# A change to a kernel

A Trainium2 kernel in Tile for eight cores. Each change is traced through the code before it is run; then its result is given, and at the end why.

## The inputs

From the reference program:

~~~python
D_MODEL = 1024
BATCH = 1
SEQ = 1024
DEPTH = 2
GRID_W = 64
CTX_LEN = 256
HEAD_DIM = 64
A_HEADS = 6
A_KV_HEADS = 2
A_GROUP = A_HEADS // A_KV_HEADS
WINDOW = 128
B_HEADS = 4
B_QK_DIM = 32
B_V_DIM = 2 * B_QK_DIM
C_HEADS = 6
C_Q_RANK = 256
C_KV_RANK = 128
C_NOPE = 64
C_ROPE = 32
C_V = 64
MIX_WIDTH = A_HEADS * HEAD_DIM + B_HEADS * B_V_DIM + C_HEADS * C_V
D_FF = 2816
Q_BLOCK = 128
ROPE_BASE = 10000.0
NORM_EPS = 1e-6
NEG_INF = -1e30
A_SCALE = HEAD_DIM ** -0.5
B_SCALE = B_QK_DIM ** -0.5
C_SCALE = (C_NOPE + C_ROPE) ** -0.5
IN_SPLITS = (A_HEADS * HEAD_DIM, A_KV_HEADS * HEAD_DIM, A_KV_HEADS * HEAD_DIM,
             B_HEADS * 2 * B_QK_DIM, B_HEADS * 2 * B_QK_DIM, B_HEADS * B_V_DIM,
             C_Q_RANK, C_KV_RANK, C_ROPE)
D_IN = (A_HEADS * HEAD_DIM + 2 * A_KV_HEADS * HEAD_DIM + 2 * B_HEADS * 2 * B_QK_DIM
        + B_HEADS * B_V_DIM + C_Q_RANK + C_KV_RANK + C_ROPE)
kernel_name = "hybrid_dit_parallel_head_groups"
~~~

The reference program's inputs, by name, type and shape, before any split over the cores:

~~~text
x: bfloat16 [1, 1024, 1024]
c: bfloat16 [1, 1024]
ctx: bfloat16 [1, 256, 1024]
c_ctx: bfloat16 [1024]
w_ada: bfloat16 [2, 1024, 6144]
b_ada: bfloat16 [2, 6144]
g_pre_mix: bfloat16 [2, 1024]
g_post_mix: bfloat16 [2, 1024]
w_in: bfloat16 [2, 1024, 1824]
win_sink: bfloat16 [2, 6]
diff_lambda_q1: bfloat16 [2, 32]
diff_lambda_k1: bfloat16 [2, 32]
diff_lambda_q2: bfloat16 [2, 32]
diff_lambda_k2: bfloat16 [2, 32]
diff_sub_norm: bfloat16 [2, 64]
mla_q_norm: bfloat16 [2, 256]
mla_w_q_up: bfloat16 [2, 256, 576]
mla_kv_norm: bfloat16 [2, 128]
mla_w_kv_up: bfloat16 [2, 128, 768]
w_out: bfloat16 [2, 1024, 1024]
g_pre_ffn: bfloat16 [2, 1024]
g_post_ffn: bfloat16 [2, 1024]
w_gate: bfloat16 [2, 1024, 2816]
w_up: bfloat16 [2, 1024, 2816]
w_down: bfloat16 [2, 2816, 1024]
~~~

## The kernel

This version passes the check below. Parts that the changes do not touch are left out, as marked.

~~~python
import math
import ml_dtypes
import numpy as np
import concourse.bass as bass
from concourse import mybir
from concourse.libnrt import PhysicalAddress, get_dma_mask_from_physical, logical_to_physical_core_id
from concourse.kernels.custom_comms.mesh import tile_mesh_allgather_device
BF = mybir.dt.bfloat16
F32 = mybir.dt.float32
AF = mybir.ActivationFunctionType
ALU = mybir.AluOpType
AX = mybir.AxisListType
GROUPS = [list(range(8))]
EPS = 1e-6
NEG = -1e30
SA = 64 ** -0.5
# ... lines 17 to 22 stand in the diff
def _const_tables():
    def angles(pos, r):
        f = 10000.0 ** (-np.arange(0, r, 2, dtype=np.float64) / r)
        return pos[:, None] * f[None, :]
    n = np.arange(1024)
    row, col = (n // 64).astype(np.float64), (n % 64).astype(np.float64)
    def table(dim):
        half = dim // 2
        out = np.zeros((dim, 1024))
        for hi, pos in enumerate((row, col)):
# ... lines 33 to 37 left out
    angA = np.concatenate([a64, a64], 0)
    angB = np.concatenate([a32] * 4, 0)
    angC = np.zeros((128, 1024))
    angC[64:96] = a32
    tabs = np.zeros((8, 128, 6, T), np.float32)
    for r in range(8):
        sl = slice(r * 128, (r + 1) * 128)
        for i, a in enumerate((angA, angB, angC)):
            tabs[r, :, 2 * i, :128] = np.cos(a[:, sl])
            tabs[r, :, 2 * i + 1, :128] = np.sin(a[:, sl])
            tabs[r, :, 2 * i, 128:] = 1.0
    masks = np.zeros((8, 128, 2, 128), np.float32)
    q, k = np.arange(128)[:, None], np.arange(128)[None, :]
    for r in range(8):
        masks[r, :, 0] = np.where(k >= q, 0.0, NEG) if r > 0 else NEG
        masks[r, :, 1] = np.where(k <= q, 0.0, NEG) if r < 7 else NEG
    def rot(dim, total):
        half = dim // 2
        quarter = half // 2
        m = np.zeros((total, total), np.float32)
# ... lines 58 to 62 left out
    ident = np.eye(128, dtype=np.float32)
# ... lines 64 to 67 left out
    def add(name, m):
# ... lines 69 to 72 left out
    for g in range(2):
        z = np.zeros((128, 1), np.float32)
        add(f"IA{g}", np.concatenate([ident[:, 64 * g:64 * g + 64], z], 1))
        add(f"RA{g}", np.concatenate([rA[:, 64 * g:64 * g + 64], z], 1))
    for g in range(2):
        for nm, m in (("I", ident), ("R", rB)):
            o = np.zeros((128, 97), np.float32)
            o[:, 0:32] = m[:, 64 * g:64 * g + 32]
            o[:, 64:96] = m[:, 64 * g + 32:64 * g + 64]
            add(f"{nm}B{g}", o)
    mC = np.zeros((128, 96), np.float32)
    mC[64:96, 64:96] = rB[64:96, 64:96]
    iC = np.zeros((128, 96), np.float32)
    iC[:96] = np.eye(96)
    add("IC", iC)
    add("RC", mC)
    for nm, m in (("IR", ident), ("RR", rB)):
        o = np.zeros((128, 33), np.float32)
# ... lines 91 to 97 stand in the diff
    ones[:, 3] = EPS
    return tabs, masks.astype(ml_dtypes.bfloat16), mats, off, ones
def kernel(tc, ins, outs):
    nc = tc.nc
    out = outs[0]
# ... lines 103 to 111 left out
    def gated(i, on):
        tc.add_manual_dep(i.ins, on.ins.name, SYNC, reason="load order")
    class Bk:
        def __init__(self):
            self.first = None
            self.last = None
    def after(i, prev):
        if prev is not None:
            tc.add_manual_dep(i.ins, prev.ins.name, NOSYNC, reason="psum group order")
    def seq(bk, o, pairs):
        n = len(pairs)
        for k, (l, r) in enumerate(pairs):
            i = nc.tensor.matmul(o, lhsT=l, rhs=r, start=(k == 0), stop=(k == n - 1))
            after(i, bk.last)
            bk.last = i
    def inter(bk, o, l, r, stop):
        i = nc.tensor.matmul(o, lhsT=l, rhs=r, start=bk.first is None, stop=stop, skip_group_check=True)
        if bk.first is None:
            bk.first = i
        else:
            after(i, bk.first)
        return i
    def bc(ap, shape, axis):
        return ap.unsqueeze(axis).to_broadcast(shape)
    with (
        tc.sbuf_pool(name="const", bufs=1) as cst,
        tc.sbuf_pool(name="work", bufs=1) as wk,
        tc.sbuf_pool(name="ring", bufs=5) as ring,
    ):
        def wslot():
            return ring.tile([128, 6144], BF, name="w", tag="w")
        crow = cst.tile([16, 128], BF, name="crow")
        nc.scalar.dma_start(crow[0:8], ins["c"][0].rearrange("(k p) -> k p", p=128))
        nc.scalar.dma_start(crow[8:16], ins["c_ctx"][:].rearrange("(k p) -> k p", p=128))
        mats = cst.tile([128, mats_np.shape[1]], BF, name="mats")
        nc.scalar.dma_start(mats[:, 0:128], mats_d[:, 0:128])
        wa1 = wslot()
        wa1v = wa1[:, 0:2048].rearrange("p (k c) -> p k c", k=8)
        nc.sync.dma_start(wa1v, ins["w_ada"][0, :, bass.ds(pid * 256, 256)].rearrange("(k p) c -> p k c", p=128))
        xrow = wk.tile([128, 1024], BF, name="xrow", tag="Ob")
        nc.sync.dma_start(xrow[:], ins["x"][0])
        cxrow = wk.tile([32, 1024], BF, name="cxrow", tag="OT")
        nc.sync.dma_start(cxrow[:], ins["ctx"][0])
        nc.scalar.dma_start(mats[:, 128:], mats_d[:, 128:])
        brow = cst.tile([96, 128], BF, name="brow")
        nc.scalar.dma_start(brow[:], ins["b_ada"][:].rearrange("l (t p) -> (l t) p", p=128))
        NG = 72
        grow = cst.tile([NG, 128], BF, name="grow")
        for i, nme in enumerate(("g_pre_mix", "g_post_mix", "g_pre_ffn", "g_post_ffn")):
            nc.gpsimd.dma_start(grow[16 * i:16 * i + 16], ins[nme][:].rearrange("l (t p) -> (l t) p", p=128))
# ... lines 162 to 168 stand in the diff
        lam4 = cst.tile([128, 4, 2, 32], BF, name="lam4")
        for i, nme in enumerate(("diff_lambda_q1", "diff_lambda_k1", "diff_lambda_q2", "diff_lambda_k2")):
            nc.gpsimd.dma_start(lam4[:, i], ins[nme][:].partition_broadcast(128))
        sinkb = cst.tile([128, 2, 6], BF, name="sinkb")
        nc.gpsimd.dma_start(sinkb[:], ins["win_sink"][:].partition_broadcast(128))
        dsnb = cst.tile([128, 2, 64], BF, name="dsnb")
        nc.gpsimd.dma_start(dsnb[:], ins["diff_sub_norm"][:].partition_broadcast(128))
        def mat(n, rows=slice(0, 128), cols=None):
            o, w = off[n]
            c = w if cols is None else cols
            return mats[rows, o:o + c]
        ident = mat("ident")
        onesb = cst.tile([128, 128], BF, name="onesb")
# ... lines 182 to 188 stand in the diff
        QC = wk.tile([128, 6, T], BF, name="QC")
        KGA = wk.tile([128, 8, 6, T], BF, name="KGA", tag="KGA")
        KGC = wk.tile([128, 8, 6, T], BF, name="KGC")
        mxA = cst.tile([128, 2, 6, 3], F32, name="mxA")
        Vx = wk.tile([128, 12, 65], BF, name="Vx")
# ... lines 194 to 197 left out
        zeros = [zero(nc.gpsimd, KS), nc.gpsimd.memset(Vx[:], 1.0), nc.gpsimd.memset(Vc[:], 1.0), zero(nc.gpsimd, KGC, slice(96, 128))]
        zero(nc.vector, KGA, slice(96, 128))
        for t in (QA, QB, QC):
            zeros.append(zero(nc.gpsimd, t))
        AD = cst.tile([128, 96, 2], F32, name="AD")
        bT = cst.tile([128, 96], F32, name="bT")
        gT = cst.tile([128, NG], F32, name="gT")
        cs = cst.tile([128, 2, 8], BF, name="cs")
        xT = wk.tile([128, 8, T], F32, name="xT")
        lamv = cst.tile([128, 2], F32, name="lamv")
        dsn = cst.tile([128, 2, 64], F32, name="dsn")
        sinkf = cst.tile([128, 2, 6], F32, name="sinkf")
        nsink = cst.tile([128, 2, 6], F32, name="nsink")
        sinkp = cst.tile([128, 2], F32, name="sinkp")
        nsinkp = cst.tile([128, 2], F32, name="nsinkp")
        coef = cst.tile([128, 2, 6, 8, 2], F32, name="coef")
        ag1 = cst.tile([2, 256], F32, name="ag1")
        ag1g = wk.tile([2, 8, 256], F32, name="ag1g", tag="bigf")
        ag2 = cst.tile([128, 20], F32, name="ag2")
        ag2g = cst.tile([128, 8, 20], F32, name="ag2g")
        def ada_coefs(l, s):
# ... lines 219 to 221 left out
            if s in (0, 3):
                nc.vector.tensor_copy(coef[:, l, s], src)
            else:
                gb = bc(gT[:, g + 8 * l:g + 8 * l + 8], [128, 8, 2], 2)
                if s in (1, 4):
                    nc.vector.scalar_tensor_tensor(out=coef[:, l, s], in0=src, scalar=1.0, in1=gb, op0=ALU.add, op1=ALU.mult)
                else:
                    nc.vector.tensor_tensor(out=coef[:, l, s], in0=src, in1=gb, op=ALU.mult)
        last_exp = [None]
        def rstd(psrc, n, NT, nm):
            r = wk.tile([128, T], F32, name=nm, tag="rstd", bufs=3)
            nc.scalar.activation(r[:, 0:NT], psrc, AF.Ln, bias=eps, scale=1.0 / n)
            last_exp[0] = nc.scalar.activation(r[:, 0:NT], r[:, 0:NT], AF.Exp, scale=-0.5)
            return r
        def colsum(ps, sqs, NT, nm, obufs=1):
            o = ps.tile([128, 512], F32, name=nm, tag="one", bufs=obufs)
            seq(Bk(), o[:, 0:NT], [(onesb[:], s) for s in sqs])
            return o[:, 0:NT]
        KSP = [(0, 2), (2, 3), (5, 3)]
        def split_tt(out, in0, r, NT, op, ksp=KSP):
            for (k0, n) in ksp:
                e = nc.gpsimd if k0 >= 5 else nc.vector
                i1 = bc(r[:, 0:NT], [128, n, NT], 1) if len(r.shape) == 2 else r[:, k0:k0 + n, 0:NT]
                e.tensor_tensor(out=out[:, k0:k0 + n, 0:NT], in0=in0[:, k0:k0 + n, 0:NT], in1=i1, op=op)
        def cf(l, s, k0, n, v, w):
            return coef[:, l, s, k0:k0 + n, v:v + 1].to_broadcast([128, n, w])
        def pre_stats(ps, NT, obufs=1):
            sq = wk.tile([128, 8, T], BF, name="sq", tag="sq")
            for (k0, n) in KSP:
# ... lines 251 to 258 stand in the diff
            if s_sh == 0 and l == 0:
                for ks in ((0, 4), (4, 4)):
                    nc.vector.tensor_tensor(out=tmp[:, ks[0]:ks[0] + 4], in0=xT[:, ks[0]:ks[0] + 4], in1=bc(r[:], [128, 4, T], 1), op=ALU.mult)
            else:
                split_tt(tmp, xT, r[:], NT, ALU.mult)
            if NT > 128:
                nc.gpsimd.tensor_tensor(out=tmp[:, :, 128:T], in0=tmp[:, :, 128:T], in1=cf(l, s_sh + 1, 0, 8, 1, 32), op=ALU.mult)
                nc.gpsimd.tensor_tensor(out=h[:, :, 128:T], in0=tmp[:, :, 128:T], in1=cf(l, s_sh, 0, 8, 1, 32), op=ALU.add)
            for k in range(8):
                if k < 5:
                    nc.vector.tensor_scalar(out=h[:, k, 0:128], in0=tmp[:, k, 0:128], scalar1=coef[:, l, s_sh + 1, k, 0:1], scalar2=coef[:, l, s_sh, k, 0:1], op0=ALU.mult, op1=ALU.add)
                else:
# ... lines 271 to 277 stand in the diff
                e[q] = i
                return i
            B3 = [(0, 3), (3, 3), (6, 2)]
            sq = wk.tile([128, 8, T], BF, name="sq", tag="sq")
            yy = wk.tile([128, 8, T], BF, name="yy", tag="VG")
            xy = wk.tile([128, 8, T], BF, name="xy", tag="KC")
            y = wk.tile([128, 8, T], F32, name="yt", tag="bigf")
            tmp = wk.tile([128, 8, T], F32, name="tmp", tag="tmp")
# ... lines 286 to 294 stand in the diff
                    on("P", nc.tensor.matmul(o[:, n], lhsT=onesb[:], rhs=src[:, k, n], start=k == 0, stop=k == 7, skip_group_check=True))
            def tt(q, out, a, b, op):
                eng = nc.gpsimd if q == "G" else nc.vector
                return on(q, eng.tensor_tensor(out=out, in0=a, in1=b, op=op))
            for b, (k0, m) in enumerate(B3):
                ks = slice(k0, k0 + m)
                a3 = acc[b][:, 0:m * T].rearrange("p (k t) -> p k t", k=m)
                on("A", nc.scalar.activation(sq[:, ks, n], a3[:, :, n], AF.Square))
                tt("D", y[:, ks, 0:128], a3[:, :, 0:128], cf(l, s, k0, m, 0, 128), ALU.mult)
                if NT > 128:
# ... lines 305 to 315 stand in the diff
            summ(s2, yy, 0, 6)
# ... lines 317 to 349 stand in the diff
            nc.tensor.transpose(p[:], crow[:], ident[0:16, 0:16])
            silu_c = nc.scalar.activation(cs[:].rearrange("p v k -> p (v k)"), p[:], AF.Silu)
            pr = ps0.tile([2, 512], F32, name="pr", tag="pr", bufs=2)
            bk_ada = Bk()
            seq(bk_ada, pr[:, 0:256], [(cs[:, :, k], wa1v[:, k]) for k in range(8)])
# ... lines 355 to 361 left out
            mark = cst.tile([2, 2], F32, name="mark")
            sent1 = nc.gpsimd.tensor_copy(mark[:], ag1[:, 0:2])
            for z in zeros:
                after(z, sent1)
            pg = ps0.tile([128, 96], BF, name="pg", tag="pa", bufs=2)
            nc.tensor.transpose(pg[:], brow[:], ident[0:96, 0:96])
# ... lines 368 to 374 stand in the diff
                c0 = (k % 4) * T
                nc.tensor.transpose(px[:, k // 4, c0:c0 + 128], xrow[:, k * 128:(k + 1) * 128], ident)
                nc.tensor.transpose(px[:, k // 4, c0 + 128:c0 + T], cxrow[:, k * 128:(k + 1) * 128], ident[0:32, 0:32])
            for b in range(2):
                nc.vector.tensor_copy(xT[:, 4 * b:4 * b + 4].rearrange("p k t -> p (k t)"), px[:, b, 0:4 * T])
# ... lines 380 to 383 left out
            ada_in = nc.vector.tensor_tensor(out=AD[:, 0:16], in0=pt[:, 0:16], in1=bc(bT[:, 0:16], [128, 16, 2], 2), op=ALU.add)
# ... lines 385 to 387 left out
            nc.vector.tensor_scalar(out=nsink[:], in0=sinkf[:], scalar1=-1.0 / SA, scalar2=None, op0=ALU.mult)
# ... lines 389 to 392 left out
            nc.vector.tensor_scalar(out=nsinkp[:], in0=sinkp[:], scalar1=-1.0 / SA, scalar2=None, op0=ALU.mult)
            lp = cst.tile([128, 2, 2, 32], F32, name="lp")
            ls = cst.tile([128, 2, 2], F32, name="ls")
            for m in range(2):
                after(nc.vector.tensor_tensor(out=lp[:, m], in0=lam4[:, 2 * m], in1=lam4[:, 2 * m + 1], op=ALU.mult), ada_sent)
            nc.vector.tensor_reduce(out=ls[:], in_=lp[:], axis=AX.X, op=ALU.add)
            after(nc.scalar.activation(ls[:], ls[:], AF.Exp), pl)
            nc.vector.tensor_tensor(out=lamv[:], in0=ls[:, 0], in1=ls[:, 1], op=ALU.subtract)
            for l in range(2):
                li = 0.8 - 0.6 * math.exp(-0.3 * l)
                nc.vector.tensor_scalar(out=lamv[:, l:l + 1], in0=lamv[:, l:l + 1], scalar1=li, scalar2=None, op0=ALU.add)
                nc.vector.tensor_scalar(out=dsn[:, l], in0=dsnb[:, l], scalar1=1.0 - li, scalar2=None, op0=ALU.mult)
        def rest_dma(gate):
            wa2 = wslot()
            wa2v = wa2[:, 0:4096].rearrange("p (k c) -> p k c", k=8)
            gated(nc.sync.dma_start(wa2v, ins["w_ada"][0, :, bass.ds(pid * 512 + 2048, 512)].rearrange("(k p) c -> p k c", p=128)), gate)
            wa3 = wslot()
            wa3v = wa3[:, 0:6144].rearrange("p (k c) -> p k c", k=8)
            d = nc.sync.dma_start(wa3v, ins["w_ada"][1, :, bass.ds(pid * 768, 768)].rearrange("(k p) c -> p k c", p=128))
            gated(d, gate)
            return wa2v, wa3v
        def rest_pe(wa2v, wa3v, pr_):
            bk = Bk()
# ... lines 416 to 422 left out
            for (t0, n, j0) in ((16, 4, 0), (48, 6, 4)):
                for v in range(2):
                    nc.vector.tensor_tensor(out=AD[:, t0:t0 + 8 * n, v].rearrange("p (r j) -> p r j", r=8), in0=g4[:, :, j0:j0 + n, v],
                                            in1=bT[:, t0:t0 + 8 * n].rearrange("p (r j) -> p r j", r=8), op=ALU.add)
# ... lines 427 to 430 left out
        for l in range(2):
            NQ = T if l == 0 else 128
            has_ctx = l == 0
# ... lines 434 to 438 left out
            VG = wk.tile([128, 8, 780], BF, name="VG", tag="VG")
            VCG = wk.tile([32, 8, 780], BF, name="VCG", tag="bigf")
            VC = wk.tile([128, 2, 780], BF, name="VC")
            with tc.psum_pool(name=f"p1_{l}", bufs=8, reuse_waits="tile") as ps:
                def one(nm):
                    return ps.tile([128, 512], F32, name=nm, tag="one")
# ... lines 445 to 447 left out
                for k0, n in ((0, 3), (3, 3), (6, 2)):
                    t = wslot()
                    v = t[:, 0:n * 1824].rearrange("p (k c) -> p k c", k=n)
                    for j in range(n):
                        d = nc.sync.dma_start(v[:, j], ins["w_in"][l, (k0 + j) * 128:(k0 + j + 1) * 128])
                        if l == 0 and k0 + j >= 4:
                            gated(d, sent1)
                    wi += [v[:, j] for j in range(n)]
                small = [nc.sync.dma_start(wkv[:], ins["mla_w_kv_up"][l].rearrange("p (h e) -> p h e", h=6))]
# ... lines 457 to 459 left out
                small.append(nc.sync.dma_start(wq[:], ins["mla_w_q_up"][l].rearrange("(k p) c -> p k c", p=128)))
                for d in small:
                    gated(d, sent1 if l == 0 else gate)
                if l == 0:
                    h_next = pre_apply(rs0, l, 0, T)
                    sxx[0] = sxx0
                h = h_next
                def proj(bk, o, c0, n):
                    seq(bk, o, [(wi[k][:, c0:c0 + n], h[:, k]) for k in range(8)])
                def rope(src, tb, rows, n):
                    t1 = wk.tile([128, 3, T], BF, name="t1", tag="t1", bufs=2)
                    t2 = wk.tile([128, 3, T], BF, name="t2", tag="t2", bufs=2)
                    for t, i in ((t1, 2 * tb), (t2, 2 * tb + 1)):
                        nc.vector.tensor_tensor(out=t[rows, 0:n], in0=src, in1=bc(tabs[rows, i], [rows.stop - rows.start, n, T], 1), op=ALU.mult)
# ... lines 474 to 488 left out
                nc.vector.scalar_tensor_tensor(out=ckn[:], in0=pc[:, 0:T], scalar=gT[:, 68 + l:69 + l], in1=rk[:], op0=ALU.mult, op1=ALU.mult)
                kv3 = pk[:, 0:480].rearrange("p (k t) -> p k t", k=3)
                a1, a2 = rope(kv3[:, 0:1], 0, full, 1)
                po = one("poA")
                bk = Bk()
                for g in range(2):
                    seq(bk, po[0:65, g * T:(g + 1) * T], [(mat(f"IA{g}"), a1[:, 0]), (mat(f"RA{g}"), a2[:, 0])])
                nc.scalar.activation(KS[0:65, 0:2], po[0:65, 0:2 * T].rearrange("p (k t) -> p k t", k=2), AF.Identity, bias=onec[0:65, 0:1])
                b1, b2 = rope(kv3[:, 1:3], 1, full, 2)
                for j in range(2):
                    po = one("poB")
                    bk = Bk()
                    for g in range(2):
                        seq(bk, po[0:97, g * T:(g + 1) * T], [(mat(f"IB{g}"), b1[:, j]), (mat(f"RB{g}"), b2[:, j])])
                    nc.scalar.activation(KS[0:97, 2 + 2 * j:4 + 2 * j], po[0:97, 0:2 * T].rearrange("p (k t) -> p k t", k=2), AF.Identity, bias=onec[0:97, 1:2])
                r96 = slice(64, 96)
                c1, c2 = rope(pc[64:96, T:2 * T].unsqueeze(1), 2, r96, 1)
                po = one("poR")
                seq(Bk(), po[64:97, 0:T], [(mat("IR", r96), c1[r96, 0]), (mat("RR", r96), c2[r96, 0])])
                nc.scalar.activation(KS[64:97, 6:12], bc(po[64:97, 0:T], [33, 6, T], 1), AF.Identity, bias=onec[64:97, 2:3])
                for b in range(2):
                    po = one("poN")
                    bk = Bk()
# ... lines 512 to 514 left out
                for V, c0, n in ((Vx, 0, 128), (Vc, 128, 32)):
                    po = one("pv")
                    bk = Bk()
# ... lines 518 to 520 left out
                    po = one("pv2")
                    seq(Bk(), po[0:n, 0:384], [(ckn[:, c0:c0 + n], wkv[:, :, 64:128])])
                    nc.vector.tensor_copy(V[:, 6:12, 0:64], po[0:n, 0:384].rearrange("p (k t) -> p k t", k=6))
                with tc.collective(replica_groups=GROUPS, shared_outs=[KGA[0:97], KGC[0:97], VG[:], VCG[:]], sems=4) as cc:
# ... lines 525 to 528 left out
                    for sem, (o, i, _) in zip(cc.sems, sends):
                        cc.remote_dma_broadcast_einops(o, i, remote_sem=sem, repeat="R p f -> S p R f")
                    for sem, (_, _, a) in zip(cc.sems, sends):
                        cc.wait_inc(sem, 16, acquire=[a])
                pq = one("pqA")
                bk = Bk()
                for j in range(3):
                    proj(bk, pq[:, j * T:(j + 1) * T], 128 * j, 128)
                pqb = one("pqB")
                bk = Bk()
                for j in range(2):
                    proj(bk, pqb[:, j * T:(j + 1) * T], 640 + 128 * j, 128)
                pqc = one("pqC")
                bk = Bk()
# ... lines 543 to 545 left out
                for g in range(2):
                    po = one("poQ")
                    bk = Bk()
# ... lines 549 to 552 left out
                for j in range(2):
                    po = one("poQB")
                    bk = Bk()
# ... lines 556 to 563 left out
            OT = wk.tile([128, 8, T], BF, name="OT", tag="OT")
            left, right = (pid + 7) % 8, (pid + 1) % 8
            KL = wk.tile([128, 2, 2, 128], BF, name="KL")
            VL = wk.tile([128, 2, 130], BF, name="VL")
            KC = wk.tile([128, 12, 256], BF, name="KC", tag="KC")
            for i, e in enumerate((left, right)):
# ... lines 570 to 572 left out
            def v_setup():
                for i, e in enumerate((left, right)):
                    gate = nc.vector.tensor_copy(VL[:, i], VG[:, bass.ds(e, 1), 0:130].rearrange("p o f -> p (o f)"))
                for i in range(4):
                    (nc.gpsimd if i % 2 else nc.vector).tensor_copy(VC[32 * i:32 * i + 32], VCG[:, i::4])
                return gate
# ... lines 579 to 581 left out
            def kloc(b, kv):
                if b == 1:
                    return KS[:, kv, 0:128]
                return KL[:, b // 2, kv]
            def vloc(b, kv):
                if b == 1:
# ... lines 588 to 594 stand in the diff
                    return ps.tile([128, 512], F32, name=nm, tag="one", bufs=NACC)
                if has_ctx:
                    oc = one("oc")
                    ocb = [Bk() for _ in range(4)]
                def ctxmax(Qs, kidx, n, negm_c, col):
# ... lines 600 to 606 left out
                def aug(dst, row, n, nm_x, xcol, nm_c, ccol):
# ... lines 608 to 614 left out
                    if has_ctx:
# ... lines 616 to 623 left out
                xs, full_t = slice(0, 128), slice(0, NQ)
# ... lines 625 to 629 left out
                if has_ctx:
# ... lines 631 to 636 left out
                def max_band(hq):
# ... lines 638 to 640 left out
                    bk = Bk()
# ... lines 642 to 645 left out
                def max_pair(q0, k0, q1, k1, dst):
                    b = unit("bc")
                    seq(Bk(), b[:, 0:256], [(q0, k0)])
                    seq(Bk(), b[:, 256:512], [(q1, k1)])
                    nc.vector.tensor_reduce(out=dst, in_=b[:].rearrange("p (h k) -> p h k", h=2), axis=AX.X, op=ALU.max)
                def max_half(q, K, slot, j, dst):
                    b = unit("bx")
                    seq(Bk(), b[:], [(q, K[:, 4 * j:4 * j + 4, slot, 0:128])])
                    nc.vector.tensor_reduce(out=dst, in_=b[:], axis=AX.X, op=ALU.max)
                def fin(nm, mx):
                    nc.vector.tensor_reduce(out=nm[:], in_=mx, axis=AX.X, op=ALU.max, negate=True)
                def exps(items, scale, nm):
# ... lines 658 to 666 left out
                    def make(ch):
                        def s_part():
                            b = unit("s" + nm)
                            o = 0
                            for pairs, wd, _ in ch:
                                seq(Bk(), b[:, o:o + wd], pairs)
                                o += wd
                            p = wk.tile([128, 512], BF, name="p" + nm, tag="pt", bufs=7)
                            nc.scalar.activation(p[:, 0:o], b[:, 0:o], AF.Exp, scale=scale)
                            def pv_part():
                                oo = 0
                                for _, wd, pv in ch:
# ... lines 679 to 686 left out
                def run_exp(u):
                    pend.append(u())
                    if len(pend) > 2:
                        pend.pop(0)()
# ... lines 691 to 714 left out
                def norm_diff(o0, o1, n, dst):
# ... lines 716 to 718 left out
                    nc.vector.tensor_scalar(out=rec[:, 1, 0:n], in0=rec[:, 1, 0:n], scalar1=lamv[:, l:l + 1], scalar2=None, op0=ALU.mult)
# ... lines 720 to 722 left out
                    nc.vector.tensor_tensor(out=d0[:, 0:n], in0=o0[:, :, 0:64], in1=bc(rec[:, 0, 0:n], [128, n, 64], 2), op=ALU.mult)
                    nc.vector.tensor_tensor(out=d1[:, 0:n], in0=o1[:, :, 0:64], in1=bc(rec[:, 1, 0:n], [128, n, 64], 2), op=ALU.mult)
                    nc.vector.tensor_tensor(out=d0[:, 0:n], in0=d0[:, 0:n], in1=d1[:, 0:n], op=ALU.subtract)
                    nc.vector.tensor_tensor(out=d1[:, 0:n], in0=d0[:, 0:n], in1=d0[:, 0:n], op=ALU.mult)
                    nc.vector.tensor_reduce(out=ss[:, 0:n], in_=d1[:, 0:n], axis=AX.X, op=ALU.add)
                    nc.scalar.activation(ss[:, 0:n], ss[:, 0:n], AF.Ln, bias=eps, scale=1.0 / 64)
                    nc.scalar.activation(ss[:, 0:n], ss[:, 0:n], AF.Exp, scale=-0.5)
                    nc.vector.tensor_tensor(out=d0[:, 0:n], in0=d0[:, 0:n], in1=bc(ss[:, 0:n], [128, n, 64], 2), op=ALU.mult)
                    nc.vector.tensor_tensor(out=dst, in0=d0[:, 0:n], in1=bc(dsn[:, l], [128, n, 64], 1), op=ALU.mult)
                cqn = wk.tile([128, 2, T], BF, name="cqn")
                def cq_norm():
                    sqq = wk.tile([128, 2, T], BF, name="sqq", tag="sqk", bufs=2)
                    nc.scalar.activation(sqq[:], cq[:], AF.Square)
                    so = unit("sqs")
                    seq(Bk(), so[:, 0:T], [(onesb[:], sqq[:, j]) for j in range(2)])
                    rq = rstd(so[:, 0:T], 256, T, "rq")
                    for j in range(2):
                        nc.vector.scalar_tensor_tensor(out=cqn[:, j], in0=cq[:, j], scalar=gT[:, 64 + 2 * l + j:65 + 2 * l + j], in1=rq[:], op0=ALU.mult, op1=ALU.mult)
                cqt = {}
                def cq_up(b):
                    pu = unit("pu")
                    bk = Bk()
# ... lines 745 to 748 left out
                def cq_out(b):
                    c1, c2 = cqt[b]
                    po = unit("poQC")
                    bk = Bk()
# ... lines 753 to 755 left out
                nc.vector.tensor_scalar(out=mxA[:, l, :, 2], in0=nsink[:, l], scalar1=-1.0, scalar2=None, op0=ALU.mult)
# ... lines 757 to 765 left out
                if has_ctx:
# ... lines 767 to 776 left out
                for i, u in enumerate(maxB[:3]):
# ... lines 778 to 781 left out
                oA = one("oA")
                oAb = Bk()
                def pv_x(bk, acc, c, vt, stop):
                    return lambda p, o: inter(bk, acc[:, c:c + 65], p[:, o:o + 128], vt, stop)
                late, turn = [], [None]
                def ordered(i):
                    after(i, turn[0])
                    turn[0] = i
                def pv_ctx(bk, acc, c, vt, stop, ocs):
                    def f(p, o):
                        ordered(inter(bk, acc[:, c:c + 65], p[:, o:o + 128], vt, stop))
                        if has_ctx:
                            for g, cc_ in ocs:
                                late.append(lambda g=g, cc_=cc_: ordered(inter(ocb[g], oc[32 * g:32 * g + 32, cc_ * 65:(cc_ + 1) * 65], p[:, o + 128:o + T], vt, stop)))
# ... lines 796 to 799 left out
                for kv in range(2):
                    for blk in range(3):
# ... lines 802 to 804 left out
                        def pv(p, o, kv=kv, blk=blk):
                            for j in range(3):
                                hq = 3 * kv + j
                                inter(oAb, oA[:, hq * 65:(hq + 1) * 65], p[:, o + j * 128:o + (j + 1) * 128], vloc(blk, kv), False)
                        itA.append((pairs, 384, pv))
                for kv in range(2):
                    for t in range(2):
                        def pv(p, o, kv=kv, t=t):
                            for j in range(3):
                                hq = 3 * kv + j
# ... lines 815 to 820 stand in the diff
                mb = maxB[3:]
                mb.insert(2, lambda: cq_out(1))
                mix(mb, eA)
                fin(nmB, mxB[:])
                if has_ctx:
# ... lines 826 to 841 left out
                oB = [one("oB0"), one("oB1")]
                oBb = [Bk(), Bk()]
# ... lines 844 to 848 left out
                for t in range(2):
                    for m in range(2):
                        for hq in range(4):
                            itB.append(([(KC[:, 2 + hq, 128 * t:128 * t + 128], qb(hq, m, full_t))], NQ, pv_ctx(oBb[m], oB[m], hq * 65, VC[:, t, (2 + hq) * 65:(3 + hq) * 65], t == 1, [(hq, 2 + m)])))
                eB = [lambda u=u: run_exp(u) for u in exps(itB, SB, "B")]
                mix(maxC[3:], eB[:-5])
                fin(nmC, mxC[:])
                if has_ctx:
# ... lines 857 to 863 left out
                oC = one("oC")
                oCb = Bk()
# ... lines 866 to 869 left out
                for t in range(2):
                    for hq in range(6):
                        itC.append(([(KC[:, 6 + hq, 128 * t:128 * t + 128], qc(hq, full_t))], NQ, pv_ctx(oCb, oC, hq * 65, VC[:, t, (6 + hq) * 65:(7 + hq) * 65], t == 1, heads6(hq, 4))))
                oB3 = [o[:, 0:260].rearrange("p (h e) -> p h e", h=4) for o in oB]
                norm_diff(oB3[0], oB3[1], 4, Ob[:, 384:640].rearrange("p (h e) -> p h e", h=4))
                if has_ctx:
# ... lines 876 to 878 left out
                eC = exps(itC, SC, "C")
                for u in eC[:8]:
                    run_exp(u)
                if l == 0:
                    rest_pe(*wa23, unit("ada"))
                def o_trans(ks):
                    pot = ps.tile([128, 1024], BF, name="pot", tag="u", bufs=8 - NACC)
                    n = len(ks)
                    for i, k in enumerate(ks):
# ... lines 888 to 895 stand in the diff
                if has_ctx:
# ... lines 897 to 902 stand in the diff
                        prev = None
                        for c, o in ((0, 0), (1, 128), (2, 192), (4, 320), (5, 448)):
                            i = nc.tensor.transpose(potc[64 * e:64 * e + 64, o:o + 128], Oc[:, c], ident)
                            after(i, prev)
                            prev = i
                        nc.vector.tensor_copy(OT[64 * e:64 * e + 64, :, 128:T], potc[64 * e:64 * e + 64, 0:512].rearrange("p (k t) -> p k t", k=8)[:, :, 32 * e:32 * e + 32])
            if l == 1:
                og = wk.tile([128, 2, 8, 512], BF, name="og", tag="KGA")
                xhi = wk.tile([128, 8, 128], BF, name="xhi", tag="Ob")
                xlo = wk.tile([128, 8, 128], BF, name="xlo", tag="OT")
                xo = wk.tile([128, 1024], BF, name="xo")
                def final_rows(ps, acc, last):
                    sq = wk.tile([128, 8, T], BF, name="sq", tag="sq")
                    y = wk.tile([128, 8, 128], BF, name="yb", tag="hT")
                    xr = [ps.tile([128, 512], F32, name="xr", tag="pgt") for _ in range(2)]
                    yr = [ps.tile([128, 512], F32, name="yr", tag="put") for _ in range(2)]
                    st = ps.tile([128, 512], F32, name="st", tag="one", bufs=1)
                    pe = [last]
# ... lines 921 to 928 left out
                    for b, (k0, n) in enumerate([(0, 3), (3, 3), (6, 2)]):
                        a3 = acc[b][:, 0:n * T].rearrange("p (k t) -> p k t", k=n)[:, :, 0:128]
                        nc.scalar.activation(sq[:, k0:k0 + n, 0:128], a3, AF.Square)
                        nc.vector.tensor_tensor(out=y[:, k0:k0 + n], in0=a3, in1=cf(1, 5, k0, n, 0, 128), op=ALU.mult)
                    for k in range(8):
                        mm(st[:, 0:1], sq[:, k, 0:128], onesb[:, 0:1], k == 0, k == 7)
                        if k in (2, 5, 7):
# ... lines 936 to 968 stand in the diff
                sl = nc.scalar.preload_act_table_set("silu_and_others")
                after(sl, last_exp[0])
                dacc = [ps.tile([128, 512], F32, name="dacc", tag="acc", bufs=3) for _ in range(3)]
                dbk = [Bk() for _ in range(3)]
                for fg in range(11):
                    t = wslot()
# ... lines 975 to 978 left out
                    dl = [nc.sync.dma_start(wg, ins["w_gate"][l, :, f0:f0 + 256].rearrange("(k p) c -> p k c", p=128))]
                    dl.append(nc.sync.dma_start(wu, ins["w_up"][l, :, f0:f0 + 256].rearrange("(k p) c -> p k c", p=128)))
                    dl.append(nc.sync.dma_start(wd, ins["w_down"][l, f0:f0 + 256].rearrange("(k p) c -> p k c", p=128)))
                    if fg < 4:
                        for d in dl:
                            gated(d, gate)
                    pgt = ps.tile([128, 512], F32, name="pgt", tag="pgt")
                    put = ps.tile([128, 512], F32, name="put", tag="put")
                    for (o, w) in ((pgt, wg), (put, wu)):
                        bk = Bk()
                        for j in range(2):
                            seq(bk, o[:, j * NQ:(j + 1) * NQ], [(w[:, k, j * 128:(j + 1) * 128], h[:, k, 0:NQ]) for k in range(8)])
                    sg = wk.tile([128, 2, T], F32, name="sg", tag="sg", bufs=2)
                    at = wk.tile([128, 2, T], BF, name="at", tag="at", bufs=3)
                    si = nc.scalar.activation(sg[:, :, 0:NQ], pgt[:, 0:2 * NQ].rearrange("p (k t) -> p k t", k=2), AF.Silu)
                    after(si, sl)
                    if fg == 10:
                        after(nc.scalar.preload_act_table_set(LNEXP), si)
                    nc.vector.tensor_tensor(out=at[:, :, 0:NQ], in0=sg[:, :, 0:NQ], in1=put[:, 0:2 * NQ].rearrange("p (k t) -> p k t", k=2), op=ALU.mult)
                    for d in range(8):
# ... lines 999 to 1005 stand in the diff
            for arm in tc.SwitchCoreId([mybir.EngineType.Pool]):
                me = arm.logical % 8
                ranks = [logical_to_physical_core_id(arm.logical - me + r, arm.node_id_4) for r in range(8)]
                masks_to = [get_dma_mask_from_physical(p, ranks[0]) for p in ranks]
                pa = PhysicalAddress.from_phys(ranks[0], node_id=arm.node_id_4)
# ... lines 1011 to 1026 left out
~~~

## The check

Each version is built for the chip and then run in the instruction-level simulator with its race detector on. The run must end, and the outputs must be finite and agree with the reference within bounds. A version can fail by a data race, a semaphore race, a deadlock, NaN or inf, wrong values, a read of memory that it has not written, or a refusal by the build. The simulator fills memory that was never written with NaN and refuses most reads of bytes that still belong to an earlier tile. Tile gives a tile its slot at its first write; tiles of one tag take their slots in the order in which the code first writes them, while other ready work may be reordered; a deadlock over slots is found when the kernel is built.

## Change 1, to the kernel above

~~~diff
--- before.py
+++ after.py
@@ -17,6 +17,7 @@
 SB = 32 ** -0.5
 SC = 96 ** -0.5
 T = 160
+NEPS = 1024 * EPS
 def input_shard_spec():
     s = ("core_a", "core_b", "hbm")
     return {"x": (None, s, None), "ctx": (None, s, None)}
@@ -91,7 +92,8 @@
         o[64:96, 0:32] = m[64:96, 64:96]
         add(nm, o)
     mats = np.concatenate(cols, 1).astype(ml_dtypes.bfloat16)
-    ones = np.zeros((128, 4), np.float32)
+    ones = np.zeros((128, 5), np.float32)
+    ones[:, 4] = NEPS
     ones[64, 0] = 1.0
     ones[32, 1] = ones[96, 1] = 1.0
     ones[96, 2] = 1.0
@@ -162,7 +164,7 @@
         nc.gpsimd.dma_start(grow[64:68], ins["mla_q_norm"][:].rearrange("l (t p) -> (l t) p", p=128))
         nc.gpsimd.dma_start(grow[68:70], ins["mla_kv_norm"][:])
         nc.gpsimd.dma_start(grow[70:72], ins["mla_kv_norm"][:])
-        onec = cst.tile([128, 4], F32, name="onec")
+        onec = cst.tile([128, 5], F32, name="onec")
         nc.scalar.dma_start(onec[:], ones_d[:])
         tabs = cst.tile([128, 6, T], F32, name="tabs")
         masks = cst.tile([128, 2, 128], BF, name="masks")
@@ -182,7 +184,7 @@
         nc.vector.memset(onesb[:], 1.0)
         identf = cst.tile([2, 2], F32, name="identf")
         nc.vector.tensor_copy(identf[:], mats[0:2, 0:2])
-        eps = onec[:, 3:4]
+        eps, neps = onec[:, 3:4], onec[:, 4:5]
         KS = wk.tile([128, 12, T], BF, name="KS")
         QA = wk.tile([128, 6, T], BF, name="QA")
         QB = wk.tile([128, 4, 2, T], BF, name="QB")
@@ -251,8 +253,11 @@
                 nc.scalar.activation(sq[:, k0:k0 + n, 0:NT], xT[:, k0:k0 + n, 0:NT], AF.Square)
             so = colsum(ps, [sq[:, k, 0:NT] for k in range(8)], NT, "ssum", obufs)
             sx0 = wk.tile([128, T], F32, name="sxx0", tag="sxx", bufs=2)
-            nc.vector.tensor_copy(sx0[:, 0:NT], so)
-            return rstd(so, 1024, NT, "rs"), sx0
+            nc.vector.tensor_scalar(out=sx0[:, 0:NT], in0=so, scalar1=NEPS, scalar2=None, op0=ALU.add)
+            r = wk.tile([128, T], F32, name="rs", tag="rstd", bufs=3)
+            nc.scalar.activation(r[:, 0:NT], so, AF.Ln, bias=neps)
+            nc.scalar.activation(r[:, 0:NT], r[:, 0:NT], AF.Exp, scale=-0.5)
+            return r, sx0
         def pre_apply(r, l, s_sh, NT):
             tmp = wk.tile([128, 8, T], F32, name="tmp", tag="tmp")
             h = wk.tile([128, 8, T], BF, name="hT", tag="hT")
@@ -271,7 +276,8 @@
                     nc.scalar.activation(h[:, k, 0:128], tmp[:, k, 0:128], AF.Identity, bias=coef[:, l, s_sh, k, 0:1], scale=coef[:, l, s_sh + 1, k, 0:1])
             return h
         sxx = [None]
-        def join_norm(ps, acc, last, l, s, l2, s_sh, NT):
+        P4T = (("one", 1), ("pgt", 2), ("put", 2))
+        def join_norm(ps, tags, acc, last, l, s, l2, s_sh, NT):
             e = {"P": last}
             def on(q, i):
                 after(i, e.get(q))
@@ -286,9 +292,7 @@
             h = wk.tile([128, 8, T], BF, name="hT", tag="hT")
             sx2 = wk.tile([128, T], F32, name="sxx", tag="sxx", bufs=2)
             vt = wk.tile([128, T], F32, name="vt", tag="sqk", bufs=2)
-            s1 = ps.tile([128, 512], F32, name="s1", tag="one", bufs=1)
-            s2 = ps.tile([128, 512], F32, name="s2", tag="pgt")
-            s3 = ps.tile([128, 512], F32, name="s3", tag="put")
+            s1, s2, s3 = [ps.tile([128, 512], F32, name=nm, tag=tg, bufs=b) for nm, (tg, b) in zip(("s1", "s2", "s3"), tags)]
             n = slice(0, NT)
             def summ(o, src, k0, m):
                 for k in range(k0, k0 + m):
@@ -305,11 +309,11 @@
                     tt("D", y[:, ks, 128:T], a3[:, :, 128:T], cf(l, s, k0, m, 1, 32), ALU.mult)
                 summ(s1, sq, k0, m)
             r1 = wk.tile([128, T], F32, name="r1", tag="rstd", bufs=3)
-            on("A", nc.scalar.activation(yy[:, 0:3, n], y[:, 0:3, n], AF.Square))
-            on("A", nc.scalar.activation(r1[:, n], s1[:, n], AF.Ln, bias=eps, scale=1.0 / 1024))
-            on("A", nc.scalar.activation(r1[:, n], r1[:, n], AF.Exp, scale=-0.5))
-            on("A", nc.scalar.activation(yy[:, 3:6, n], y[:, 3:6, n], AF.Square))
-            on("A", nc.scalar.activation(yy[:, 6:8, n], y[:, 6:8, n], AF.Square))
+            for b, (k0, m) in enumerate(B3):
+                if b == 1:
+                    on("A", nc.scalar.activation(r1[:, n], s1[:, n], AF.Ln, bias=neps))
+                    on("A", nc.scalar.activation(r1[:, n], r1[:, n], AF.Exp, scale=-0.5))
+                on("A", nc.scalar.activation(yy[:, k0:k0 + m, n], y[:, k0:k0 + m, n], AF.Square))
             tt("G", xy[:, 0:3, n], xT[:, 0:3, n], y[:, 0:3, n], ALU.mult)
             tt("D", xy[:, 3:6, n], xT[:, 3:6, n], y[:, 3:6, n], ALU.mult)
             tt("D", xy[:, 6:8, n], xT[:, 6:8, n], y[:, 6:8, n], ALU.mult)
@@ -317,33 +321,38 @@
             summ(s3, xy, 0, 6)
             summ(s2, yy, 6, 2)
             summ(s3, xy, 6, 2)
-            def part(q, out, a, r, op):
-                k0, m = (0, 5) if q == "D" else (5, 3)
+            def part(q, out, a, r, op, k0, m):
                 b = bc(r[:, n], [128, m, NT], 1) if len(r.shape) == 2 else r[:, k0:k0 + m, n]
                 tt(q, out[:, k0:k0 + m, n], a[:, k0:k0 + m, n], b, op)
-            part("G", y, y, r1[:], ALU.mult)
-            part("G", xT, xT, y, ALU.add)
-            part("D", y, y, r1[:], ALU.mult)
+            part("G", y, y, r1[:], ALU.mult, 5, 3)
+            part("G", xT, xT, y, ALU.add, 5, 3)
+            part("D", y, y, r1[:], ALU.mult, 0, 5)
             tt("D", vt[:, n], s2[:, n], r1[:, n], ALU.mult)
+            part("D", xT, xT, y, ALU.add, 0, 2)
             on("D", nc.vector.scalar_tensor_tensor(out=vt[:, n], in0=s3[:, n], scalar=2.0, in1=vt[:, n], op0=ALU.mult, op1=ALU.add))
+            part("D", xT, xT, y, ALU.add, 2, 2)
             tt("D", vt[:, n], vt[:, n], r1[:, n], ALU.mult)
+            part("D", xT, xT, y, ALU.add, 4, 1)
             tt("D", vt[:, n], vt[:, n], sxx[0][:, n], ALU.add)
-            on("D", nc.vector.tensor_scalar(out=sx2[:, n], in0=vt[:, n], scalar1=0.0, scalar2=None, op0=ALU.max))
-            sxx[0] = sx2
             r2 = wk.tile([128, T], F32, name="r2", tag="rstd", bufs=3)
-            on("A", nc.scalar.activation(r2[:, n], sx2[:, n], AF.Ln, bias=eps, scale=1.0 / 1024))
-            last_exp[0] = on("A", nc.scalar.activation(r2[:, n], r2[:, n], AF.Exp, scale=-0.5))
-            part("D", xT, xT, y, ALU.add)
-            part("D", tmp, xT, r2[:], ALU.mult)
-            part("G", tmp, xT, r2[:], ALU.mult)
+            on("G", nc.gpsimd.tensor_scalar(out=r2[:, n], in0=vt[:, n], scalar1=NEPS, scalar2=-0.5, op0=ALU.max, op1=ALU.pow))
+            part("D", tmp, xT, r2[:], ALU.mult, 0, 2)
+            part("G", tmp, xT, r2[:], ALU.mult, 5, 3)
+            def h_x(k):
+                on("D", nc.vector.tensor_scalar(out=h[:, k, 0:128], in0=tmp[:, k, 0:128], scalar1=coef[:, l2, s_sh + 1, k, 0:1], scalar2=coef[:, l2, s_sh, k, 0:1], op0=ALU.mult, op1=ALU.add))
+            h_x(0)
+            h_x(1)
+            part("D", tmp, xT, r2[:], ALU.mult, 2, 3)
             if NT > 128:
                 tt("G", tmp[:, :, 128:T], tmp[:, :, 128:T], cf(l2, s_sh + 1, 0, 8, 1, 32), ALU.mult)
                 tt("G", h[:, :, 128:T], tmp[:, :, 128:T], cf(l2, s_sh, 0, 8, 1, 32), ALU.add)
-            for k in range(8):
+            for k in range(2, 8):
                 if k < 5:
-                    on("D", nc.vector.tensor_scalar(out=h[:, k, 0:128], in0=tmp[:, k, 0:128], scalar1=coef[:, l2, s_sh + 1, k, 0:1], scalar2=coef[:, l2, s_sh, k, 0:1], op0=ALU.mult, op1=ALU.add))
+                    h_x(k)
                 else:
-                    on("A", nc.scalar.activation(h[:, k, 0:128], tmp[:, k, 0:128], AF.Identity, bias=coef[:, l2, s_sh, k, 0:1], scale=coef[:, l2, s_sh + 1, k, 0:1]))
+                    last_exp[0] = on("A", nc.scalar.activation(h[:, k, 0:128], tmp[:, k, 0:128], AF.Identity, bias=coef[:, l2, s_sh, k, 0:1], scale=coef[:, l2, s_sh + 1, k, 0:1]))
+            on("D", nc.vector.tensor_scalar(out=sx2[:, n], in0=vt[:, n], scalar1=NEPS, scalar2=None, op0=ALU.max))
+            sxx[0] = sx2
             return h
         with tc.psum_pool(name="ps0", bufs=1, reuse_waits="tile") as ps0:
             p = ps0.tile([128, 16], BF, name="pc", tag="pa", bufs=2)
@@ -368,7 +377,8 @@
             nc.vector.tensor_copy(bT[:], pg[:])
             pg2 = ps0.tile([128, NG], BF, name="pg2", tag="pa", bufs=2)
             nc.tensor.transpose(pg2[:], grow[:], ident[0:NG, 0:NG])
-            nc.vector.tensor_copy(gT[:], pg2[:])
+            nc.vector.tensor_scalar(out=gT[:, 0:64], in0=pg2[:, 0:64], scalar1=32.0, scalar2=None, op0=ALU.mult)
+            nc.vector.tensor_copy(gT[:, 64:NG], pg2[:, 64:NG])
             px = ps0.tile([128, 2, 1024], BF, name="px")
             ada_mm = bk_ada.last
             for k in range(8):
@@ -588,7 +598,7 @@
                     return Vx[:, kv]
                 return VL[:, b // 2, kv * 65:(kv + 1) * 65]
             with tc.psum_pool(name=f"p2_{l}", bufs=1, reuse_waits="tile") as ps:
-                NACC = 4 if has_ctx else 3
+                NACC = 4
                 def unit(nm):
                     return ps.tile([128, 512], F32, name=nm, tag="u", bufs=8 - NACC)
                 def one(nm):
@@ -815,6 +825,17 @@
                                 pv_ctx(oAb, oA, hq * 65, VC[:, t, kv * 65:(kv + 1) * 65], t == 1, heads6(hq, 0))(p, o + j * NQ)
                         itA.append(([(KC[:, kv, 128 * t:128 * t + 128], QA[:, 3 * kv:3 * kv + 3, full_t])], 3 * NQ, pv))
                 gate = v_setup()
+                wo = []
+                for j in range(2):
+                    t = wslot()
+                    v = t[:, 0:4096].rearrange("p (k c) -> p k c", k=4)
+                    d = nc.sync.dma_start(v, ins["w_out"][l, j * 512:(j + 1) * 512].rearrange("(k p) c -> p k c", p=128))
+                    gated(d, gate)
+                    wo += [v[:, i] for i in range(4)]
+                acc = []
+                bks = [Bk() for _ in range(3)]
+                def wo_mm(k, d, stop):
+                    return inter(bks[d // 3], acc[d // 3][:, (d % 3) * T:(d % 3) * T + NQ], wo[k][:, d * 128:(d + 1) * 128], OT[:, k, 0:NQ], stop)
                 if l == 0:
                     wa23 = rest_dma(gate)
                 eA = [lambda u=u: run_exp(u) for u in exps(itA, SA, "A")]
@@ -888,8 +909,18 @@
                         nc.tensor.transpose(pot[:, i * 128:(i + 1) * 128], Ob[:, k * 128:(k + 1) * 128], ident)
                     nc.vector.tensor_copy(OT[:, ks[0]:ks[0] + n, 0:128], pot[:, 0:128 * n].rearrange("p (k t) -> p k t", k=n))
                 o_trans(range(0, 5))
-                for u in eC[8:]:
-                    run_exp(u)
+                if has_ctx:
+                    for u in eC[8:]:
+                        run_exp(u)
+                else:
+                    acc[:] = [one("acc") for _ in range(3)]
+                    todo = [(d, k) for d in range(8) for k in range(5)]
+                    for i, u in enumerate(eC[8:]):
+                        run_exp(u)
+                        for d, k in todo[5 * i:5 * i + 5]:
+                            ordered(wo_mm(k, d, False))
+                    for d, k in todo[5 * len(eC[8:]):]:
+                        ordered(wo_mm(k, d, False))
                 flush()
                 oC3 = oC[:, 0:390].rearrange("p (h e) -> p h e", h=6)
                 norm_plain(oC3[:, :, 0:64], 6, oC3[:, :, 64], Ob[:, 640:1024].rearrange("p (h e) -> p h e", h=6))
@@ -897,6 +928,11 @@
                     oc3 = oc[:, 0:390].rearrange("p (h e) -> p h e", h=6)
                     norm_plain(oc3[:, 4:6, 0:64], 2, oc3[:, 4:6, 64], Oc[:, 4:6])
                 o_trans(range(5, 8))
+                if not has_ctx:
+                    for d in range(8):
+                        for k in range(5, 8):
+                            last_wo = wo_mm(k, d, k == 7)
+                    h = join_norm(ps, (("u", 8 - NACC),) * 3, acc, last_wo, l, 2, l, 3, NQ)
                 if has_ctx:
                     potc = ps.tile([128, 1024], BF, name="potc", tag="u", bufs=8 - NACC)
                     for e in range(2):
@@ -936,33 +972,20 @@
                             for kk in range({2: 0, 5: 3, 7: 6}[k], k + 1):
                                 mm(yr[kk // 4][:, (kk % 4) * 128:(kk % 4 + 1) * 128], y[:, kk], ident, True, True)
                     r = wk.tile([128, 1], F32, name="rfin")
-                    nc.scalar.activation(r[:], st[:, 0:1], AF.Ln, bias=eps, scale=1.0 / 1024)
+                    nc.scalar.activation(r[:], st[:, 0:1], AF.Ln, bias=neps)
                     nc.scalar.activation(r[:], r[:], AF.Exp, scale=-0.5)
                     xs_ = wk.tile([128, 2, 512], F32, name="xs", tag="tmp")
                     for b in range(2):
                         nc.scalar.copy(xs_[:, b], xr[b][:])
                         nc.vector.scalar_tensor_tensor(out=xo[:, b * 512:(b + 1) * 512], in0=yr[b][:], scalar=r[:, 0:1], in1=xs_[:, b], op0=ALU.mult, op1=ALU.add)
             with tc.psum_pool(name=f"p4_{l}", bufs=2, reuse_waits="tile") as ps:
-                wo = []
-                for j in range(2):
-                    t = wslot()
-                    v = t[:, 0:4096].rearrange("p (k c) -> p k c", k=4)
-                    d = nc.sync.dma_start(v, ins["w_out"][l, j * 512:(j + 1) * 512].rearrange("(k p) c -> p k c", p=128))
-                    gated(d, gate)
-                    wo += [v[:, i] for i in range(4)]
-                acc = [ps.tile([128, 512], F32, name="acc", tag="acc", bufs=3) for _ in range(3)]
-                bks = [Bk() for _ in range(3)]
-                def wo_mm(k, d, stop):
-                    return inter(bks[d // 3], acc[d // 3][:, (d % 3) * T:(d % 3) * T + NQ], wo[k][:, d * 128:(d + 1) * 128], OT[:, k, 0:NQ], stop)
-                k_early = 0 if has_ctx else 5
-                for d in range(8):
-                    for k in range(k_early):
-                        wo_mm(k, d, False)
-                for d in range(8):
-                    for k in range(k_early, 8):
-                        last_wo = wo_mm(k, d, k == 7)
-                h = join_norm(ps, acc, last_wo, l, 2, l, 3, NQ)
-                if l == 1:
+                if l == 0:
+                    acc[:] = [ps.tile([128, 512], F32, name="acc", tag="acc", bufs=3) for _ in range(3)]
+                    for d in range(8):
+                        for k in range(8):
+                            last_wo = wo_mm(k, d, k == 7)
+                    h = join_norm(ps, P4T, acc, last_wo, l, 2, l, 3, NQ)
+                else:
                     nc.gpsimd.memset(og[:].rearrange("p h r f -> p (h r f)").bitcast(F32), 0.0)
                     nc.gpsimd.tensor_copy(xhi[:], xT[:, :, 0:128])
                     nc.gpsimd.tensor_tensor(out=xlo[:], in0=xT[:, :, 0:128], in1=xhi[:], op=ALU.subtract)
@@ -999,7 +1022,7 @@
                         for j in range(2):
                             last_dn = inter(dbk[d // 3], dacc[d // 3][:, (d % 3) * T:(d % 3) * T + NQ], wd[:, j, d * 128:(d + 1) * 128], at[:, j, 0:NQ], fg == 10 and j == 1)
                 if l == 0:
-                    h_next = join_norm(ps, dacc, last_dn, 0, 5, 1, 0, NQ)
+                    h_next = join_norm(ps, P4T, dacc, last_dn, 0, 5, 1, 0, NQ)
                 else:
                     final_rows(ps, dacc, last_dn)
         with tc.collective(replica_groups=GROUPS, shared_outs=[og[:]], sems=8) as cc:
~~~

### Trace

1. Hunks in order.
 - `NEPS = 1024 * EPS`; `ones` and `onec` grow to five columns, with `neps` at column 4.
 - `pre_stats` builds `sx0` and `r` itself (tags `sxx`, `rstd`).
 - `join_norm` takes a `tags` triple for s1, s2, s3.
 - r1 uses `neps`; the yy squares become a loop.
 - `part` takes k0 and m; D work is cut and interleaved; r2 is a GpSimd max/pow; `sx2` moves to the end; `last_exp` becomes an Identity.
 - `gT[:, 0:64]` is multiplied by 32.
 - `NACC = 4` in both layers (tags `one`, `u`).
 - The `wo` tiles and DMAs move into p2, before `rest_dma` (ring tag `w`).
 - In layer 1 the output projection and `join_norm` run in p2, on `one` and `u`.
 - `final_rows` uses `neps`; p4 keeps the projection for layer 0 only.

2. Does the constant column exist before use? `ones[:, 4] = NEPS` is set on a (128, 5) array, and `nc.scalar.dma_start(onec[:], ones_d[:])` fills all five columns. `ones_d` is declared in left-out lines, so its shape there is not visible. The `onec` tile grows by 4 bytes a partition.

3. Is the factor 32 carried consistently? Now r = (sum + 1024·eps)^-0.5, which is the old rstd divided by 32. `grow` rows 0..63 hold the four g vectors (4 × 16), exactly the scaled columns. In `ada_coefs`, s = 1, 4 give (1+src)·g and s = 2, 5 give src·g, so both carry 32; shifts 0, 3 use no g. Columns 64..69 serve `rk` and `rq`; `rq` still calls `rstd` with `eps`, and those columns stay unscaled. `final_rows` multiplies y with coefficient 5 (×32) by r/32. Each product comes out as before.

4. Is the running sum consistent? `sx0` is sum + NEPS. In the join, vt = (s2·r1 + 2·s3)·r1 + sxx, where y carries 32 and r1 carries 1/32, so vt = new sum + NEPS. r2 = max(vt, NEPS)^-0.5 matches the old formula, and `sx2` keeps the offset for the next join. The base of pow is at least 0.001024, so neither NaN nor inf arises. The factor of 1024 in the squared bf16 `yy` is well inside the exponent range.

5. Is the new GpSimd op legal? `r2` and `vt` are SBUF F32 tiles. The Trainium skill's PSUM page forbids GpSimd any PSUM operand; none is used here, since s2 and s3 are read by D. The Trainium skill does not say whether pow is available on that engine; no printed line refuses it.

6. Are the interleaved D parts complete? xT: D covers 0:2, 2:4, 4:5 and G covers 5:8. tmp: D covers 0:2 and 2:5, G covers 5:8. h: `h_x(0)`, `h_x(1)`, then k = 2, 3, 4 on D and 5, 6, 7 on A. `h_x(0)` follows the tmp 0:2 product. With NT = 160, G's `tmp[:, :, 128:T]` multiply is traced after all three tmp products. Cross-engine reads of r2 and tmp are ordinary tile accesses, which receive semaphores. D waits for G's pow, and that pow needs only vt, written earlier on D; there is no cycle. The final `sx2` reads vt before any later tile takes its slot.

7. Tag `sxx`, two buffers: sx0 slot 0, first sx2 slot 1, second sx2 slot 0 after sx0's last read in the first join, third slot 1. Each join reads only the previous one. The third is written and never read, which needs no extra slot.

8. Banks in p2: `one` 4 + `u` 8 − 4 = 8 in both layers, the whole of PSUM. In layer 1 the printed `one` tiles are oA, oB0, oB1, oC, then acc0..2. Can the acc tiles get slots? acc0 takes oA's bank, acc1 oB0's, acc2 oB1's. `o_trans(range(0, 5))` reads Ob 0:640, which is made from A and B, so their normalisations are traced before the first `wo_mm`. oC keeps its own bank while acc is written. The wait points only backwards.

9. Early loop: `todo` has 8 × 5 = 40 entries. Trip 0 takes (0,0)..(0,4), trip 1 takes d = 1; the tail begins at 5·len(eC[8:]), so no pair is lost or repeated, whatever that length. The second pass adds k = 5, 6, 7. Each acc bank gets eight k for each d.

10. Do the flags survive several columns in one bank? `inter` sets `start` only on the bank's first matmul, and `after(i, bk.first)` holds the rest behind it. By the Trainium skill's PSUM page, that first matmul clears the bits of the whole bank × quadrants; d = 1 at column 160 and d = 2 at 320 then overwrite first and accumulate afterwards. `ordered` chains forward from earlier PV matmuls, so no reversed edge appears.

11. s1, s2, s3 on `u` in layer 1: first writes come in the order s1, s2, s3 after the last `pot`. Three live tiles fit four banks. The banks are distinct, so one group's clear cannot touch another's.

12. SBUF aliases in the moved join: `yy` takes tag VG, `xy` KC, `y` bigf, `h` hT. Are their former tiles still needed? VG and KC are last read by attention scores and PV, all traced before `flush()` and the join. VCG was copied in `v_setup`; the old h was consumed by the projections. og, xhi and xlo are allocated later and reuse KGA, Ob and OT after those reads.

13. Ring, layer 0, five slots: wa1 and three w_in tiles are finished with by p1; then wo0, wo1, wa2, wa3 enter. fg0 takes the fifth, and fg1 waits for a release. wo0 and wo1 are read in p4 and wa2, wa3 by `rest_pe` in p2, none behind a later sync DMA. Left-out lines may take another slot (wkv, wq), but their readers are projections too. `gate` is assigned immediately before the wo DMAs.

14. Python names: `acc` is one list filled by `acc[:] =`, so `wo_mm` sees the filled banks; layer 1 sets `h` before p4's gate matmuls read it.

15. Activation tables: `last_exp` is now the last Identity of the A chain, after the join's Ln and Exp, so `sl` remains behind them.

16. Forecast: no fault is found. The riskiest new access is acc taking the banks of oA, oB0 and oB1 inside p2; it closes with the normalisations standing before `o_trans(range(0, 5))`. The remaining doubt is pow on GpSimd and the left-out constant declaration. A pass is expected.

Verdict before the run: it passes the check (chance of passing: 79 in 100).

### Result

The version was refused by the build.

~~~text
AssertionError: tensor_scalar on nc.gpsimd: op0=max and op1=pow must each be one of bypass, add, subtract, mult, max, min, is_equal, is_gt, is_ge, is_le, is_lt, the Pool engine's TENSOR_SCALAR op set (neuron-cc: NCC_IXCG966 "Instruction engine check failed (Pool)"; a bit-vector op pair is a Vector-engine-only form there, NCC_IBIR766). not_equal and the bit-vector ops run on nc.vector.tensor_scalar; divide, pow, mod and abs_max on neither engine's tensor_scalar
~~~

## Trying a fix

The build refuses `tensor_scalar` on `nc.gpsimd` with op0=max and op1=pow: max is in the printed Pool set, pow is not, and the message adds that pow runs on neither engine's `tensor_scalar`. Change 1 brings this in through the `r2` line of `join_norm`, which replaced the Ln and Exp activations; it is the only printed use of pow. Moving it to `nc.vector` would therefore fail as well. A repair has to supply max(vt, NEPS)^-0.5 from legal instructions. Since `vt` already holds the sum plus NEPS, the Ln needs neither bias nor scale, and an Exp with scale -0.5 finishes it. The clamped value is exactly `sx2`, so its Vector instruction moves ahead of the Ln, and feeding both uses from it avoids a second clamp.

~~~diff
--- before.py
+++ after.py
@@ -336,5 +336,8 @@
             tt("D", vt[:, n], vt[:, n], sxx[0][:, n], ALU.add)
             r2 = wk.tile([128, T], F32, name="r2", tag="rstd", bufs=3)
-            on("G", nc.gpsimd.tensor_scalar(out=r2[:, n], in0=vt[:, n], scalar1=NEPS, scalar2=-0.5, op0=ALU.max, op1=ALU.pow))
+            on("D", nc.vector.tensor_scalar(out=sx2[:, n], in0=vt[:, n], scalar1=NEPS, scalar2=None, op0=ALU.max))
+            sxx[0] = sx2
+            on("A", nc.scalar.activation(r2[:, n], sx2[:, n], AF.Ln))
+            on("A", nc.scalar.activation(r2[:, n], r2[:, n], AF.Exp, scale=-0.5))
             part("D", tmp, xT, r2[:], ALU.mult, 0, 2)
             part("G", tmp, xT, r2[:], ALU.mult, 5, 3)
@@ -352,6 +355,4 @@
                 else:
                     last_exp[0] = on("A", nc.scalar.activation(h[:, k, 0:128], tmp[:, k, 0:128], AF.Identity, bias=coef[:, l2, s_sh, k, 0:1], scale=coef[:, l2, s_sh + 1, k, 0:1]))
-            on("D", nc.vector.tensor_scalar(out=sx2[:, n], in0=vt[:, n], scalar1=NEPS, scalar2=None, op0=ALU.max))
-            sxx[0] = sx2
             return h
         with tc.psum_pool(name="ps0", bufs=1, reuse_waits="tile") as ps0:
~~~

Vector max, Ln and Exp all stand elsewhere in the kernel, so the refusal goes. The A chain puts Ln and Exp after the squares and before the Identities that set `last_exp`; D's clamp follows the last read of the old `sxx`, so no cycle arises and no tile is added. What remains is what the refusal may have hidden: the layer 1 projection and join in p2, with eight banks taken and `acc` reusing `one`. The recount finds those waits pointing backwards. Chance of passing: 83 in 100.

The patched version passed the check.

The run confirms the cure: the patched version, not run on a chip, passes with the Ln and Exp pair in every join. It gives up computing `r2` on GpSimd and deferring `sx2` behind the `h` writes; the rest of change 1 stays. The moved projection, the early `wo` loads and `NACC = 4` passed with it, though no run tested any of them alone. The recount of the waits on `acc` rests in part on left-out lines, since the normalisation that reads `oA` is not printed. The printed lines show no other place to mend.

## Why change 1 failed

The rule that decides the case comes from the build's message: an ALU op must belong to the op set that the issuing engine has for the instruction. The build applies it before any simulation, so step 4's sound argument about the base of the power could not help. Before the change these lines were protected because `join_norm` took its inverse roots on ScalarE and clamped on VectorE.

On a chip. The build refuses this version, so no program exists and nothing reaches a chip.

The trace in hindsight. Step 5 went wrong. It reached the right line and asked whether `pow` is available on that engine, then closed on "no printed line refuses it". That closes a step on the absence of a rule; only the PSUM operand ban was tested. Step 16 named `pow` as a remaining doubt and still forecast a pass.

The printed code held a warning, not a proof. Every inverse root in the printed lines of the passing kernel is `AF.Ln` followed by `AF.Exp` with `scale=-0.5`, and none of those lines uses `ALU.pow` or issues `tensor_scalar` on `nc.gpsimd`. The explicit list appears only in the message.

The other doubt of step 16, the left-out constant declaration, did not come true: the patched version passed with five columns in `ones` and `onec`. Steps 3 and 4 on the factor 32 and NEPS hold, since the patched version keeps both.

To carry over. When a change issues an ALU op on an engine's `tensor_scalar` and no printed line of the passing kernel uses that op in that instruction on that same engine, treat its membership in that engine's op set as an open risk, even where another engine already runs it: the message here lists `max` for the Pool engine's `tensor_scalar` and rules out `pow` on both the Pool and the Vector engine's.
